# A change to a kernel

A Trainium2 kernel in raw Bass. Each change is traced through the code before it is run; then its result is given, and at the end why.

## The inputs

From the reference program:

~~~python
D_MODEL = 1024
BATCH = 1
SEQ = 256
DEPTH = 1
N_MEM = 256
MEM_HEADS = 4
MEM_HEAD_DIM = 128
MEM_WIDTH = MEM_HEADS * MEM_HEAD_DIM
GDN_HEADS = 4
GDN_HEAD_DIM = 128
GDN_WIDTH = GDN_HEADS * GDN_HEAD_DIM
GDN_CONV = 4
GDN_CHUNK = 64
CONV_WIDTH = 512
SHORT_CONV = 3
N_BRANCH = 3
N_EXPERTS = 32
TOP_K = 4
D_FF_EXPERT = 1024
SWIGLU_LIMIT = 7.0
SWIGLU_ALPHA = 1.702
MOE_BLOCK = 256
LN_EPS = 1e-5
RMS_EPS = 1e-6
DEEPNORM_ALPHA = (2 * DEPTH) ** 0.25
DEEPNORM_BETA = (8 * DEPTH) ** -0.25
IN_SPLIT_SIZES = (3 * GDN_WIDTH, GDN_HEADS, GDN_HEADS, GDN_WIDTH,
                  CONV_WIDTH, CONV_WIDTH, CONV_WIDTH, MEM_WIDTH, N_BRANCH * D_MODEL)
D_IN_PROJ = 3 * GDN_WIDTH + 2 * GDN_HEADS + GDN_WIDTH + 3 * CONV_WIDTH + MEM_WIDTH + N_BRANCH * D_MODEL
kernel_name = 'hybrid_gdn_shortconv_memxattn_moe_deepnorm'
_drawn_inputs = setup_inputs
def setup_inputs(seed: int = 0) -> dict:
    key = jax.random.key(seed)
    ks = jax.random.split(key, 24)
    f32 = jnp.float32
    L = DEPTH
    def nrm(k, shape, scale):
        return jax.random.normal(k, shape, f32) * scale
    dt = jnp.exp(jax.random.uniform(ks[7], (L, GDN_HEADS), f32, float(np.log(1e-3)), float(np.log(1e-1))))
    return {
        'x': nrm(ks[0], (BATCH, SEQ, D_MODEL), 1.0),
        'mem': nrm(ks[1], (BATCH, N_MEM, D_MODEL), 1.0),
        'ln0_g': 1.0 + nrm(ks[2], (D_MODEL,), 0.02),
        'ln0_b': nrm(ks[3], (D_MODEL,), 0.02),
        'w_in': nrm(ks[4], (L, D_MODEL, D_IN_PROJ), D_MODEL ** -0.5),
        'conv_qkv': nrm(ks[5], (L, GDN_CONV, 3 * GDN_WIDTH), GDN_CONV ** -0.5),
        'conv_mix': nrm(ks[6], (L, SHORT_CONV, CONV_WIDTH), SHORT_CONV ** -0.5),
        'a_log': jnp.log(jax.random.uniform(ks[8], (L, GDN_HEADS), f32, 1.0, 16.0)),
        'dt_bias': dt + jnp.log(-jnp.expm1(-dt)),
        'gdn_norm': 1.0 + nrm(ks[9], (L, GDN_HEAD_DIM), 0.02),
        'w_mem_kv': nrm(ks[10], (L, D_MODEL, 2 * MEM_WIDTH), D_MODEL ** -0.5),
        'w_br': nrm(ks[11], (L, N_BRANCH, GDN_WIDTH, D_MODEL), GDN_WIDTH ** -0.5),
        'w_o': nrm(ks[12], (L, D_MODEL, D_MODEL), DEEPNORM_BETA * D_MODEL ** -0.5),
        'ln1_g': 1.0 + nrm(ks[13], (L, D_MODEL), 0.02),
        'ln1_b': nrm(ks[14], (L, D_MODEL), 0.02),
        'w_router': nrm(ks[15], (L, D_MODEL, N_EXPERTS), D_MODEL ** -0.5),
        'b_router': nrm(ks[16], (L, N_EXPERTS), 0.01),
        'w_gate_up': nrm(ks[17], (L, N_EXPERTS, D_MODEL, 2 * D_FF_EXPERT), D_MODEL ** -0.5),
        'b_gate_up': nrm(ks[18], (L, N_EXPERTS, 2 * D_FF_EXPERT), 0.01),
        'w_down': nrm(ks[19], (L, N_EXPERTS, D_FF_EXPERT, D_MODEL), DEEPNORM_BETA * D_FF_EXPERT ** -0.5),
        'b_down': nrm(ks[20], (L, N_EXPERTS, D_MODEL), 0.01),
        'ln2_g': 1.0 + nrm(ks[21], (L, D_MODEL), 0.02),
        'ln2_b': nrm(ks[22], (L, D_MODEL), 0.02),
    }
def setup_inputs(seed=0):
    import zlib
    import numpy as np
    out = dict(_drawn_inputs(seed))
    spreads = {}
    factors = {'gdn_norm': 4.293,
     'b_router': 2.933,
     'b_gate_up': 8.0,
     'b_down': 8.0,
     'ln2_g': 2.751,
     'ln2_b': 2.828}
    for name, (base, spread) in spreads.items():
        noise = np.random.default_rng([zlib.crc32(name.encode()), seed]).standard_normal(out[name].shape)
        drawn = base * np.exp(spread * noise) if base else spread * noise
        out[name] = __import__('jax').numpy.asarray(drawn.astype(out[name].dtype))
    for name, factor in factors.items():
        out[name] = (out[name] * factor).astype(out[name].dtype)
    return out
~~~

## The kernel

This version passes the check below. Parts that the changes do not touch are left out, as marked.

~~~python
from contextlib import ExitStack
import concourse.bass as bass
from concourse import mybir
F32 = mybir.dt.float32
F32R = mybir.dt.float32r
I32 = mybir.dt.int32
U32 = mybir.dt.uint32
BF16 = mybir.dt.bfloat16
ALU = mybir.AluOpType
ACT = mybir.ActivationFunctionType
AX = mybir.AxisListType
P = 128
D = 1024
T = 256
NT = T // P
KD = D // P
H = 4
DH = 128
W = H * DH
NMEM = 256
CHUNK = 64
NPB = NT * H
LEVELS = 6
NE = 32
TOPK = 4
FF = 1024
CAP = 64
EXTRA = T * TOPK // CAP
ITEMS = NE + EXTRA + 1
SLOT = 4096
RAW = 3
PIECE = SLOT // 4
SPLITS = 3
EC = 6
RING = 10
ROUND = 5
ROUNDS = (NE - 2) // ROUND
TABLES = NE - 5
assert ROUND * EC % RING == 0 and ROUNDS * ROUND == NE - 2
LN_EPS = 1e-5
RMS_EPS = 1e-6
ALPHA = 2 ** 0.25
LIMIT = 7.0
SWIGLU_ALPHA = 1.702
NOT_HERE = 1000.0
BIG = 1e30
C_QKV, C_AB = 0, 3 * W
C_Z = C_AB + 2 * H
C_XC, C_GB, C_GC, C_QM = C_Z + W, C_Z + 2 * W, C_Z + 3 * W, C_Z + 4 * W
C_GL = C_Z + 5 * W
MIXER_SLOTS = (
# ... lines 52 to 55 left out
    + [("wo", 0), ("wo", W)]
)
N_MIX = len(MIXER_SLOTS)
GDN_STEPS = (
    ["scalars", "decay", "norms", "lengths", "scores", "tokens"]
    + ["lx0"] + [f"{half}{n}" for n in range(1, LEVELS) for half in ("lx", "xlx")]
    + ["kcum"]
    + [f"{half}{n}" for n in range(T // CHUNK) for half in ("vnew", "state")]
    + ["olen", "onorm"]
)
def mixer_schedule():
    order = [("memT", n) for n in range(3)] + [("prep", 0), ("memT", 3), ("prep", 1), ("prep", 2), ("ln", 0, 0)]
    order += [("km", 0), ("ln", 0, 1), ("km", 1), ("km", 2), ("km", 3)]
    order += [("hT", t, j) for t in range(NT) for j in range(2)] + [("ab", 0), ("abT", 0), ("log decay",)]
    order += [("vm", n) for n in range(NT)]
    order += [("g", "scalars"), ("qkv", 0), ("qkv", 1), ("g", "decay"), ("qkv", 2)]
    order += [("qkv", n) for n in range(3, 12)]
    g = [s for s in GDN_STEPS if s not in ("scalars", "decay", "olen", "onorm")]
    long = [(kind, n) for kind in ("z", "xc", "gc", "gb", "qm") for n in range(4)]
    order += [long.pop(0) for _ in range(2)]
    for unit in long:
        order += [unit]
        if unit not in (("xc", 0), ("xc", 2)):
            order += [("g", g.pop(0))]
        if unit[0] == "qm":
            order += [("score", unit[1])] + ([("soft", unit[1] - 1)] if unit[1] else [])
    order += [("soft", H - 1)]
    attention = [("pT", 0), ("pT", 1), ("ym", 0), ("pT", 2), ("ym", 1), ("pT", 3), ("ym", 2), ("ym", 3)]
    for n in range(KD):
        order += [("gate", 2, n)]
        order += [attention.pop(0)]
        order += [("g", s) for s in g[:2 if len(g) > KD - n else 1]]
        g = g[2 if len(g) > KD - n else 1:]
    assert not g and not attention
    for b in (2, 1, 0):
        order += [("gate", b, n) for n in range(KD)] if b < 2 else []
        for n in range(KD):
            order += [("br", b, n)]
            if b == 0:
                order += [("sum hi", n)] + ([("sum", n - 1)] if n else [])
            if b == 2:
                order += {0: [("g", "olen")], 3: [("g", "onorm")]}.get(n, [])
        order += [("sum", KD - 1)] if b == 0 else []
        order += [("ya", 0)] if b == 2 else []
    for n in range(2):
        order += [("wo", n, t) for t in range(NT)]
    order += [("ln", 1, t) for t in range(NT)]
    order += [("x1T", t, j) for t in range(NT) for j in range(2)] + [("logits", t) for t in range(NT)]
    order += [("rank", 0)]
    assert SPLITS == 3
    out, q = [], 0
    uses = {}
    for s in order:
        n = {"km": 1, "qkv": 1, "z": 1, "xc": 1, "gc": 1, "gb": 1, "qm": 1, "gate": 1}.get(s[0], 0)
        if s[0] == "br":
            n = s[2] % 2
            uses[s] = [q]
        if s[0] in ("vm", "wo"):
            n = 4 * (s[-1] == 0)
        if n:
            uses[s] = list(range(q, q + n))
            out += [("prep", m + SPLITS) for m in uses[s] if m + SPLITS < 4 * N_MIX]
            q += n
        out.append(s)
    assert q == 4 * N_MIX
    return out, uses
SCHEDULE, PIECES_OF = mixer_schedule()
NOT_UNITS = ("g", "prep", "ln", "ya", "sum hi", "sum", "soft", "log decay")
UNITS = [s for s in SCHEDULE if s[0] not in NOT_UNITS]
BANKS = 3
def hybrid_layer(nc, x, mem, ln0_g, ln0_b, w_in, conv_qkv, conv_mix, a_log, dt_bias, gdn_norm,
                 w_mem_kv, w_br, w_o, ln1_g, ln1_b, w_router, b_router, w_gate_up, b_gate_up,
                 w_down, b_down, ln2_g, ln2_b, out):
    with ExitStack() as ctx:
        def sb(name, shape, dt=F32, scope=ctx):
            return scope.enter_context(nc.sbuf_tensor(name, shape, dt))
        def sem(name):
            return ctx.enter_context(nc.semaphore(name))
        ROW_MIX = 4 * 3 * H
        ROW_NORM = ROW_MIX + 3 * H
        ROW_G = ROW_NORM + 1
        ROW_B, N_ROWS = ROW_G + KD, ROW_G + 2 * KD
        ps = [ctx.enter_context(nc.psum_tensor(f"bank{n}", [P, 512], F32)) for n in range(8)]
        class Space:
            def __init__(self, tensor, size):
                self.tensor, self.size, self.used = tensor, size, 0
            def at(self, start, *shape):
                n = 1
                for k in shape:
                    n *= k
                assert start + n <= self.size, (start + n, self.size)
                a = self.tensor[:, start:start + n]
                if len(shape) == 2:
                    a = a.rearrange("p (a b) -> p a b", b=shape[1])
                return a
            def new(self, *shape):
                a, n = self.at(self.used, *shape), 1
                for k in shape:
                    n *= k
                self.used += n
                return a
# ... lines 157 to 159 left out
        br_bc = sb("br_bc", [P, NE])
        ident = sb("ident", [P, P])
        ones = sb("ones", [P, P])
        block_upper = sb("block_upper", [P, P])
# ... lines 164 to 166 left out
        before = sb("before", [P, P])
        level_mask = sb("level_mask", [P, LEVELS, P], BF16)
        small_rows = sb("small_rows", [N_ROWS, P])
        small_cols = sb("small_cols", [P, N_ROWS])
        w_ab_hi = sb("w_ab_hi", [P, KD, 2 * H], F32R)
        w_ab_lo = sb("w_ab_lo", [P, KD, 2 * H], F32R)
# ... lines 173 to 189 left out
        EARLY = 22000
        e = Space(sb("early", [P, EARLY], scope=early), EARLY)
        R = 1024
        o_pad = e.used; qkv_pad = e.new(12, T + 3)
        squares = e.at(o_pad, 2 * H, T)
        T1, LTs = e.at(o_pad, NPB, P), [e.at(o_pad + R, NPB, P), e.at(o_pad + 2 * R, NPB, P)]
        nkcT, o_tok = e.at(o_pad, H, T), e.at(o_pad + R, NT, W)
        o_qkv = e.used; qkvT = e.new(12, T)
        blocks = e.at(o_qkv, LEVELS + 1, P)
        qT, kT, vT = qkvT[:, 0:H, :], qkvT[:, H:2 * H, :], qkvT[:, 2 * H:3 * H, :]
        kbe, vbeta = e.at(o_qkv + R, NPB, P), e.at(o_qkv + 2 * R, NPB, P)
        o_eb = e.used; expg = e.new(NPB, P)
        state, vnew = e.at(o_eb, H, DH), e.at(o_eb + W, H, DH)
        LT = e.new(NPB, P)
        kend = e.new(NPB, P)
# ... lines 205 to 207 left out
        decayT_o = e.used; decayT = e.new(NPB, P)
        yaT = e.at(decayT_o, H, T)
        o_gb = e.used; gb, xc = e.new(H, T), e.new(H, T)
        first_gates = e.at(o_gb, KD, T)
        upad_o = e.used; upad = e.new(H, T + 2)
        pT = e.at(upad_o, H, T)
        DEAD = e.used
        o_x = e.used; X, XT = e.new(NPB, P), e.new(NPB, P)
        lnp0 = e.at(o_x, 2, D)
        merged = e.at(o_x, KD, T)
        o_mem = e.used; mem_tok = e.new(NT, D)
        probs = e.at(o_mem, H, 2 * T).rearrange("p h (t m) -> p h t m", t=NT)
        gates = e.at(o_mem, KD, T)
        GATED = e.used
        act_hi, act_lo = (sb(n, [P, KD, T], F32R, early) for n in ("act_hi", "act_lo"))
        src_hi, src_lo = (sb(n, [P, KD, T], F32R, early) for n in ("src_hi", "src_lo"))
        w_ab, ab_rows = e.at(o_qkv + R, KD, 2 * H), e.at(o_qkv, T)
        w_hi, w_lo = (sb(n, [P, SPLITS, PIECE], F32R, early) for n in ("w_hi", "w_lo"))
        early.close()
        LATE = 36670
        l = Space(sb("late", [P, LATE]), LATE)
        first_slots = [l.new(SLOT) for _ in range(3)]
        bgu, bdown = l.new(512), l.new(512)
        gb_cols = l.new(2, KD)
        scratch = l.new(2, D)
        assert l.used <= DEAD
        x_slotT = l.new(4, P)
        x_tok = l.new(512)
        up1, gate1 = l.new(512), l.new(512)
# ... lines 237 to 254 left out
        late_slots = [l.new(SLOT) for _ in range(4)]
        x1T = l.at(l.used - KD * T, KD, T)
        X_COLS = [slice(2 * P * (b // 2) + b % 2, 2 * P * (b // 2 + 1), 2) for b in range(4)]
        RING_SLOTS = [raw[:, n, :] for n in range(RAW)] + first_slots + late_slots
# ... lines 259 to 263 left out
        x_in, mem_in = sem("x_in"), sem("mem_in")
        rows_in, ab_in, adt_in = sem("rows_in"), sem("ab_in"), sem("adt_in")
        lnp_in = [sem(f"lnp{n}_in") for n in range(3)]
        router_in, ebias_in = sem("router_in"), sem("ebias_in")
        piece_in = [sem(f"piece_in{n}") for n in range(4)]
# ... lines 269 to 276 left out
        bank_hi = sem("bank_hi")
        x1_added = sem("x1_added")
        consts, pads = sem("consts"), sem("pads")
        cols_turned, cols_ready = sem("cols_turned"), sem("cols_ready")
# ... lines 281 to 304 left out
        def bank_of(u):
            return unit_at[u] % BANKS
        def turn_of(u):
            return unit_at[u] // BANKS + 1
# ... lines 309 to 317 left out
        LO_ENGINE = ["dve" if q < 2 else "pool" if q % 2 == 0 or MIXER_SLOTS[q // 4][0] == "br" else "dve" for q in range(4 * N_MIX)]
        def lo_engine(q):
            return LO_ENGINE[q]
        def lo_count(q, who=None):
            return LO_ENGINE[:q + 1].count(who or LO_ENGINE[q])
        def piece_views(q):
            n, j = q // 4, q % 4
            kind = MIXER_SLOTS[n][0]
            flat, hi, lo = raw[:, n % RAW, :], w_hi[:, q % SPLITS, :], w_lo[:, q % SPLITS, :]
            if kind == "br":
                k, src = H, flat.rearrange("p (k n) -> p k n", k=H)[:, :, 2 * P * j:2 * P * (j + 1)]
            elif MIXER_SLOTS[n] == ("kv", W) or kind == "wo":
                k, src = 2, flat.rearrange("p (k n) -> p k n", k=KD)[:, 2 * j:2 * j + 2, :]
            else:
                k, src = KD, flat.rearrange("p (k n) -> p k n", k=KD)[:, :, P * j:P * (j + 1)]
            return src, hi.rearrange("p (k n) -> p k n", k=k), lo.rearrange("p (k n) -> p k n", k=k)
        def as_f32(a):
            return a.bitcast(F32)
        GP, GD, GA = {}, {}, {}
# ... lines 337 to 345 left out
        def act_gdn(act, name):
            a = nc.scalar
            if name == "decay":
                act.wait_ge(g_dve, GD["decay"])
                for n in range(2):
                    a.activation(expg[:, H * n:H * n + H, :].rearrange("p a b -> p (a b)"), ps[4 + n][:, :], ACT.Exp)
# ... lines 352 to 358 left out
            elif name == "tokens":
                act.wait_ge(g_pe, GP["tokens"])
                act.wait_ge(g_act, GA["decay"])
                for p in range(NPB):
                    ins = a.activation(kend[:, p, :], ps[4 + p // 4][:, (p % 4) * P:(p % 4 + 1) * P], ACT.Copy,
# ... lines 364 to 383 left out
        def nkcT_of(t):
            return nkcT[:, :, t * P:(t + 1) * P]
        def pt4(h):
            return pT[:, 2 * (h % 2):2 * (h % 2) + 2, :]
        def pe_gdn(pe, name):
            mm, tr = nc.tensor.matmul, nc.tensor.transpose
            def out4(n):
                return ps[4 + n // 4][:, (n % 4) * P:(n % 4 + 1) * P]
            def spread(a, t, n):
                return a[:, t, n:n + 1].broadcast_to([P, P])
            def chunk_T(a, p):
                return a[:, p % H, (p // H) * P:(p // H + 1) * P]
# ... lines 396 to 406 left out
            elif name == "norms":
                pe.wait_ge(g_dve_sq, 1)
                pe.wait_ge(g_dve, GD["decay"])
                pe.wait_ge(g_act, GA["decay"])
                for t in range(NT):
                    for n in range(2 * H):
# ... lines 413 to 488 left out
        def dve_gdn(v, name, step):
            d = nc.vector
            def flat(a):
                return a.rearrange("p a b -> p (a b)")
# ... lines 493 to 507 left out
            elif name == "norms":
                v.wait_ge(g_act, GA["decay"])
                step(d.tensor_tensor(bexp, bexp, beta, ALU.mult))
                step(d.tensor_copy(chunk_decay, expg[:, :, CHUNK - 1::CHUNK]))
# ... lines 512 to 539 left out
                def scaled(out, n, t, by):
                    by = by[:, t, :].rearrange("p (h a) -> p h a", a=1).broadcast_to([P, H, P])
                    return d.tensor_tensor(out[:, t * H:(t + 1) * H, :], ps[n][:, :].rearrange("p (h n) -> p h n", h=H), by, ALU.mult)
# ... lines 543 to 602 left out
        def wait_copied(eng, kind, count):
            units = [u for u in UNITS if u[0] == kind][:count]
            for b in range(BANKS):
                turns = [turn_of(u) for u in units if bank_of(u) == b]
                if turns:
                    eng.wait_ge(bank_free[b], max(turns))
        def prep_lo(eng, ops, q, who):
            if lo_engine(q) == who:
                src, hi, lo = piece_views(q)
                eng.wait_ge(split_hi, q + 1)
                ops.tensor_tensor(lo, src, as_f32(hi), ALU.subtract).then_inc(split_lo[who], 1)
        def slot_dma(sp, n):
            kind, c = MIXER_SLOTS[n]
# ... lines 616 to 629 left out
        def raw_spent(sp, n):
            for who in split_lo:
                sp.wait_ge(split_lo[who], lo_count(4 * n + 3, who))
        def chunk_dma(sp, c, gu, dn, dst, landed):
            if c < 4:
                src = gu[2 * P * c:2 * P * (c + 1), :].rearrange("(p k) n -> p (k n)", k=2)
            else:
                src = dn[4 * P * (c - 4):4 * P * (c - 3), :].rearrange("(p k) n -> p (k n)", k=4)
            sp.dma_start(dst, src).then_inc(landed, 16)
        RING_IN = raw_in + first_in + late_in
        MIXER_FILLS = [len(range(r or RAW, N_MIX, RAW)) if r < RAW else 0 for r in range(RING)]
        def ring_place(m, rounds=0):
            r = m % RING
            fill = m // RING + 1 + MIXER_FILLS[r]
            return RING_SLOTS[r], RING_IN[r], (rounds * (ROUND * EC // RING) + fill) * 16
        def item_places(i, rounds=0):
            return [ring_place(EC * i + c, rounds) for c in range(EC)]
        def further_places(i):
            return [(slot, landed, 16 * i + (count - 16 * (NE - 1))) for slot, landed, count in item_places(NE - 1)]
        def chunk_spent(eng, m, items=0):
            i, c = items + m // EC, m % EC
            if c == 3:
                eng.wait_ge(gu_done, i + 1)
            elif c == 5:
                eng.wait_ge(down_done, i + 1)
            else:
                eng.wait_ge(chunks_used, 4 * i + (c + 1 if c < 3 else 4))
        EARLY_CHUNKS = {15: 3, 16: 4, 17: 5}
        block = ctx.enter_context(nc.Block())
        @block.sync
        def _(sp):
            def bcast(dst, src, done):
                sp.dma_start(dst, src).then_inc(done, 16)
# ... lines 663 to 667 left out
            rows = small_rows
            sp.dma_start(rows[0:ROW_MIX, :], conv_qkv[0].rearrange("j (c p) -> (j c) p", p=P)).then_inc(rows_in, 16)
            sp.dma_start(rows[ROW_MIX:ROW_NORM, :], conv_mix[0].rearrange("j (c p) -> (j c) p", p=P)).then_inc(rows_in, 16)
            sp.dma_start(rows[ROW_NORM:ROW_G, :], gdn_norm).then_inc(rows_in, 16)
            sp.dma_start(rows[ROW_G:ROW_B, :], ln1_g[0].rearrange("(c p) -> c p", p=P)).then_inc(rows_in, 16)
            sp.dma_start(rows[ROW_B:N_ROWS, :], ln1_b[0].rearrange("(c p) -> c p", p=P)).then_inc(rows_in, 16)
            sp.dma_start(w_ab, w_in[0].rearrange("(k p) n -> p k n", p=P)[:, :, C_AB:C_AB + 2 * H]).then_inc(ab_in, 16)
            sp.dma_start(adt[:, 0, :], a_log.broadcast_to([P, H])).then_inc(adt_in, 16)
            sp.dma_start(adt[:, 1, :], dt_bias.broadcast_to([P, H])).then_inc(adt_in, 16)
# ... lines 677 to 690 left out
            for n, m in enumerate((ln1_g, ln1_b)):
                for c in range(2):
                    for q in range(2):
                        o = 512 * c + 256 * q
                        sp.dma_start(gb_cols[:, n, 4 * c + 2 * q:4 * c + 2 * q + 2],
                                     m[0, o:o + 2 * P].rearrange("(p k) -> p k", k=2)).then_inc(lnp_in[1], 16)
            for c in range(RAW):
                raw_spent(sp, N_MIX - RAW + (c - N_MIX) % RAW)
# ... lines 699 to 735 left out
        def _(pool):
            chain = [0]
            def step(ins):
                chain[0] += 1
                ins.then_inc(pool_chain, 1)
                pool.wait_ge(pool_chain, chain[0])
# ... lines 742 to 772 left out
            MASK_LEVEL = {("g", "tokens"): 0}
# ... lines 774 to 801 left out
        def _(act):
            chain = [0]
            a = nc.scalar
            def step(ins):
                chain[0] += 1
                ins.then_inc(act_chain, 1)
                act.wait_ge(act_chain, chain[0])
            def ln_root_of(n, t):
                act.wait_ge(ln_var, NT * n + t + 1)
                a.activation(ln_std[:, t:t + 1], ln_mv[:, t, 1:2], ACT.Sqrt, bias=eps_ln[:, 0:1]).then_inc(ln_root, 1)
            def bank(u, n=T):
                return ps[bank_of(u)][:, 0:n]
            def silu(n):
                act.wait_ge(conv_done, n + 1)
                a.activation(qkvT[:, n, :], qkvT[:, n, :], ACT.Silu).then_inc(silu_done, 1)
            act.wait_ge(consts, 2)
            a.copy(ln_std[:, 0:1], eps_ln)
            for s in SCHEDULE:
# ... lines 820 to 823 left out
                if kind == "prep":
# ... lines 825 to 833 left out
                    src, hi, _ = piece_views(q)
                    a.copy(hi, src).then_inc(split_hi, 1)
                elif kind == "memT":
                    a.copy(src_hi[:, 2 * s[1]:2 * s[1] + 2, :], bank(s, 512).rearrange("p (a b) -> p a b", a=2)).then_inc(bank_hi, 1)
# ... lines 838 to 919 left out
            def copy_rows(i):
                act.wait_ge(gathered, i + 1)
                a.copy(x_tok, ps[0][:, :]).then_inc(rows_copied, 1)
            def item(i):
                copy_rows(i + 1)
                act.wait_ge(gate_cut, i + 1)
                a.activation(sig1, gate1, ACT.Sigmoid, scale=SWIGLU_ALPHA).then_inc(sig_done, 1)
                act.wait_ge(hid_turned, i + 1)
                a.copy(hidT.rearrange("p a b -> p (a b)"), ps[3][:, :]).then_inc(hid_copied, 1)
                act.wait_ge(down_done, i + 1)
                a.copy(y_tok[0:64, :], ps[3][0:64, :]).then_inc(y_copied, 1)
# ... lines 931 to 941 left out
        def _(pe):
            mm = nc.tensor.matmul
            tr = nc.tensor.transpose
            def piece(q):
                pe.wait_ge(split_lo[lo_engine(q)], lo_count(q))
                _, hi, lo = piece_views(q)
                return hi, lo
            def three(o, l_hi, l_lo, r_hi, r_lo, start, stop):
                mm(o, l_hi, r_hi, start=start, stop=False)
                mm(o, l_hi, r_lo, start=False, stop=False)
                return mm(o, l_lo, r_hi, start=False, stop=stop)
            def project(s, rhs_hi, rhs_lo, c=0, nk=KD):
                hi, lo = piece(PIECES_OF[s][-1])
                for k in range(nk):
                    ins = three(ps[bank_of(s)][:, 0:T], hi[:, k, c * P:(c + 1) * P], lo[:, k, c * P:(c + 1) * P],
                                rhs_hi[:, k, :], rhs_lo[:, k, :], k == 0, k == nk - 1)
                ins.then_inc(bank_full[bank_of(s)], 1)
            def project_rows(s, lhs_hi, lhs_lo, sums=False):
                both = [s, s[:-1] + (1,)]
                for j, q in enumerate(PIECES_OF[s]):
                    hi, lo = piece(q)
                    if sums:
                        pe.wait_ge(sum_split, 2 * j + 2)
                    for t, u in enumerate(both):
                        if j == 0 and unit_at[u] >= BANKS:
                            pe.wait_ge(bank_free[bank_of(u)], turn_of(u) - 1)
                        for kk in range(2):
                            k = 2 * j + kk
                            ins = three(ps[bank_of(u)][:, :], lhs_hi[:, k, t * P:(t + 1) * P], lhs_lo[:, k, t * P:(t + 1) * P],
                                        hi[:, kk, :], lo[:, kk, :], k == 0, k == KD - 1)
                            if k == KD - 1:
                                ins.then_inc(bank_full[bank_of(u)], 1)
                    if j < 3:
                        ins.then_inc(joint_piece, 1)
            def residual(t):
                for k in range(KD):
                    ins = mm(ps[4 + 2 * t + k // 4][:, (k % 4) * P:(k % 4 + 1) * P], x1T[:, k, t * P:(t + 1) * P],
                             alpha_ident[:], start=(k % 4 == 0), stop=True, skip_group_check=True)
                ins.then_inc(x1_added, 1)
            def keep_warm(n):
                for _ in range(n):
                    mm(ps[7][:, 0:P], ident[:], ident[:], start=True, stop=True)
            pe.wait_ge(consts, 1)
            for s in SCHEDULE:
                kind = s[0]
                if kind == "g":
                    pe_gdn(pe, s[1])
                if kind in NOT_UNITS:
                    continue
                b = bank_of(s)
                bk = ps[b]
                if kind not in ("vm", "wo") and unit_at[s] >= BANKS:
                    pe.wait_ge(bank_free[b], turn_of(s) - 1)
                if kind == "memT":
                    if s[1] == 0:
                        pe.wait_ge(mem_in, 16)
                    for k in range(2):
                        for t in range(NT):
                            ins = tr(bk[:, k * T + t * P:k * T + (t + 1) * P],
                                     mem_tok[:, t, (2 * s[1] + k) * P:(2 * s[1] + k + 1) * P], ident[:])
                    ins.then_inc(bank_full[b], 1)
                elif kind == "km":
                    if s[1] == 0:
                        wait_copied(pe, "memT", 4)
                    project(s, src_hi, src_lo)
                elif kind == "vm":
                    if s[1] == 0:
                        project_rows(s, src_hi, src_lo)
                elif kind in ("hT", "x1T"):
                    t, j = s[1:]
                    if s == ("x1T", 0, 0):
                        keep_warm(12)
                    pe.wait_ge(ln_done, t + 1 if kind == "hT" else NT + t + 1)
                    for k in range(4):
                        ins = tr(bk[:, k * P:(k + 1) * P], hx[:, t, (4 * j + k) * P:(4 * j + k + 1) * P], ident[:])
                    ins.then_inc(bank_full[b], 1)
                elif kind == "ab":
                    pe.wait_ge(rows_in, 80)
                    tr(ps[3][:, 0:N_ROWS], small_rows[:, :], ident[0:N_ROWS, 0:N_ROWS]).then_inc(cols_turned, 1)
                    wait_copied(pe, "hT", 4)
                    pe.wait_ge(ab_split, 2)
                    for k in range(KD):
                        ins = three(bk[0:2 * H, 0:T], w_ab_hi[:, k, :], w_ab_lo[:, k, :], act_hi[:, k, :], act_lo[:, k, :],
                                    k == 0, k == KD - 1)
                    ins.then_inc(bank_full[b], 1)
                elif kind == "abT":
                    pe.wait_ge(bank_free[bank_of(("ab", 0))], turn_of(("ab", 0)))
                    for t in range(NT):
                        ins = tr(bk[:, t * 2 * H:(t + 1) * 2 * H], ab_rows[0:2 * H, t * P:(t + 1) * P], ident[0:2 * H, 0:2 * H])
                    ins.then_inc(bank_full[b], 1)
                elif kind in ("qkv", "z", "xc", "gc", "gb", "qm", "gate"):
                    project(s, act_hi, act_lo)
                elif kind == "score":
                    wait_copied(pe, "qm", s[1] + 1)
                    for t in range(NT):
                        ins = mm(bk[:, t * T:(t + 1) * T], qm[:, s[1], t * P:(t + 1) * P], kmT[:, s[1], :],
                                 start=True, stop=True)
                    ins.then_inc(bank_full[b], 1)
                elif kind == "pT":
                    pe.wait_ge(att_p, s[1] + 1)
                    for m in range(2):
                        for t in range(NT):
                            ins = tr(bk[:, m * T + t * P:m * T + (t + 1) * P], probs[:, s[1], t, m * P:(m + 1) * P], ident[:])
                    ins.then_inc(bank_full[b], 1)
                elif kind == "ym":
# ... lines 1047 to 1080 left out
            def gather():
                for t in range(NT):
                    for c in range(2):
                        ins = mm(ps[0][64 * c:64 * c + 64, :], onehot[:, t, :], hx[:, t, 512 * c:512 * (c + 1)],
                                 start=(t == 0), stop=(t == NT - 1))
                ins.then_inc(gathered, 1)
            def turn_tokens(i):
                pe.wait_ge(rows_copied, i + 1)
                for b in range(4):
                    ins = tr(ps[0][:, b * P:(b + 1) * P], x_tok[:, X_COLS[b]], ident[:])
                ins.then_inc(x_turned, 1)
            def bias():
                for c in range(2):
                    for n in range(2):
                        rows = slice(NE * (2 * n + c), NE * (2 * n + c + 1))
                        mm(ps[1 + n][64 * c:64 * c + 64, :], e_row[rows, :], bgu[rows, :], start=True, stop=False)
# ... lines 1097 to 1124 left out
            def turn_ranks(i):
                pe.wait_ge(sc_copied, i)
                for t in range(NT):
                    tr(ps[3][0:NE, t * P:(t + 1) * P], ranks[:, t, 0:NE], ident[:])
                for t in range(NT):
                    ins = tr(ps[3][0:NE, T + t * P:T + (t + 1) * P], weights[:, t, 0:NE], ident[:])
                ins.then_inc(r_cols, 1)
            def first_of_further():
                pe.wait_ge(r_turned, 1)
                mm(ps[3][0:NE, 0:1], before[0:NE, 0:NE], ext[0:NE, :], start=True, stop=True)
                mm(ps[3][:, 1:2], ones[0:NE, :], ext[0:NE, :], start=True, stop=True)
                for t in range(NT):
                    for c in range(2):
                        r = 2 * t + c
                        ins = mm(ps[3][NE * r:NE * (r + 1), P:2 * P], weights[:, t, 0:NE], ident[:], start=True, stop=True)
                ins.then_inc(r_cols, 1)
# ... lines 1141 to 1156 left out
            def turn_hidden(i):
                pe.wait_ge(hid_done, i + 1)
                for c in range(4):
                    ins = tr(ps[3][:, c * P:(c + 1) * P], h_tok[:, c:4 * P:4], ident[:])
                ins.then_inc(hid_turned, 1)
            def down(i, places):
                pe.wait_ge(hid_copied, i + 1)
                for q in range(2):
                    slot, landed, count = places[4 + q]
                    pe.wait_ge(landed, count)
                    w = slot.rearrange("p (k n) -> p k n", k=4)
                    for kk in range(4):
                        for c in range(2):
                            ins = mm(ps[3][64 * c:64 * c + 64, :], hidT[:, kk, 64 * q:64 * q + 64],
                                     w[:, kk, c * 512:(c + 1) * 512], start=(q == 0 and kk == 0),
                                     stop=(q == 1 and kk == 3))
                    ins.then_inc(chunks_used if q < 1 else down_done, 1)
            def turn_scatter(i):
                pe.wait_ge(y_copied, 2 * i + 2)
                for t in range(NT):
                    ins = tr(ps[3][:, t * P:(t + 1) * P], onehot_w[:, t, :], ident[:])
                ins.then_inc(sc_turned, 1)
            def scatter_tile(t, done=None):
                for c in range(2):
                    ins = mm(ps[4 + 2 * t + c][:, :], scatter[64 * c:64 * c + 64, t * P:(t + 1) * P],
                             y_tok[64 * c:64 * c + 64, :], start=False, stop=True, skip_group_check=True)
                    if done is not None:
                        ins.then_inc(done, 1)
            def scatter_add(i):
                pe.wait_ge(sc_copied, i + 1)
                for t in range(NT):
                    scatter_tile(t)
# ... lines 1189 to 1198 left out
            def item(i, places, tables=False):
                gate_up(i, places, tables=tables)
                scatter_add(i - 1)
                turn_hidden(i)
                turn_tokens(i + 1)
                down(i, places)
# ... lines 1205 to 1215 left out
            for t in range(NT):
                ins = tr(ps[0][:, t * P:(t + 1) * P], onehot_w[:, t, :], ident[:])
            ins.then_inc(sc_turned, 1)
            pe.wait_ge(sc_copied, n_items)
# ... lines 1220 to 1223 left out
        def _(v):
            d = nc.vector
            chain = [0]
            def step(ins):
                chain[0] += 1
                ins.then_inc(dve_chain, 1)
                v.wait_ge(dve_chain, chain[0])
            def half_stats(t, c):
                return d.bn_stats(ln_stats[t][c], hx[:, t, 512 * c:512 * c + 512])
            def variance(t):
                d.bn_aggr(ln_mv[:, t, :], tiny.at(12 * t, 12)).then_inc(ln_var, 1)
            def normalise(n, t, params=None):
                xt = hx[:, t, :]
                v.wait_ge(ln_root, NT * n + t + 1)
                step(d.reciprocal(ln_rstd[:, t:t + 1], ln_std[:, t:t + 1]))
                v.wait_ge(ln_var, NT * n + t + 1)
                if params is None:
                    ins = d.tensor_scalar(xt, xt, ln_mv[:, t, 0:1], ln_rstd[:, t:t + 1], ALU.subtract, ALU.mult)
                else:
                    step(d.scalar_tensor_tensor(out=xt, in0=xt, scalar=ln_mv[:, t, 0:1], in1=params[:, 0, :],
                                                op0=ALU.subtract, op1=ALU.mult))
                    ins = d.scalar_tensor_tensor(out=xt, in0=xt, scalar=ln_rstd[:, t:t + 1], in1=params[:, 1, :],
                                                 op0=ALU.mult, op1=ALU.add)
                ins.then_inc(ln_done, 1)
                v.wait_ge(ln_done, NT * n + t + 1)
            hi_parts = 0
            for s in SCHEDULE:
                kind = s[0]
                if kind == "g":
                    dve_gdn(v, s[1], step)
                    continue
                if kind == "prep":
                    prep_lo(v, d, s[1], "dve")
                    continue
                if kind == "ln":
                    n, t = s[1:]
                    if n == 0:
                        if t == 0:
                            v.wait_ge(x_in, 16)
                            v.wait_ge(lnp_in[0], 32)
                        step(half_stats(t, 0))
                        step(half_stats(t, 1))
                        variance(t)
                        normalise(0, t, lnp0)
                        if t == 1:
                            v.wait_ge(ab_in, 16)
                            step(d.tensor_copy(w_ab_hi[:], w_ab))
                            d.tensor_tensor(w_ab_lo[:], w_ab, as_f32(w_ab_hi[:]), ALU.subtract).then_inc(ab_split, 2)
                    elif t == 1:
                        normalise(1, t)
                    continue
                if kind == "ya":
                    v.wait_ge(ya_hi, 1)
                    d.tensor_tensor(src_lo[:, 0:H, :], yaT, as_f32(src_hi[:, 0:H, :]), ALU.subtract).then_inc(ya_split, 1)
                    continue
                if kind == "log decay":
                    v.wait_ge(ab_act, 2)
                    step(d.tensor_tensor(t_c, t_c, t_b, ALU.add))
# ... lines 1282 to 1284 left out
                    ins.then_inc(g_dve_scal, 1)
                    continue
                if kind == "soft":
                    h = s[1]
                    v.wait_ge(bank_free[bank_of(("score", h))], turn_of(("score", h)))
                    step(d.reciprocal(s_rec[:, h, :], s_sum[:, h, :]))
                    for t in range(NT):
                        ins = d.tensor_scalar(probs[:, h, t, :], probs[:, h, t, :], s_rec[:, h, t:t + 1], None, ALU.mult)
                    ins.then_inc(att_p, 1)
                    continue
                if kind == "sum":
                    c = s[1]
                    v.wait_ge(sum_hi, c + 1)
                    d.tensor_tensor(act_lo[:, c, :], merged[:, c, :], as_f32(act_hi[:, c, :]), ALU.subtract).then_inc(sum_split, 1)
                    continue
                if kind == "sum hi":
                    continue
                bk = ps[bank_of(s)]
                free = bank_free[bank_of(s)]
                def full():
                    v.wait_ge(bank_full[bank_of(s)], turn_of(s))
                if kind in ("memT", "hT", "ym"):
                    hi_parts += 1
                    v.wait_ge(bank_hi, hi_parts)
                    if kind == "memT":
                        hi, lo = (p[:, 2 * s[1]:2 * s[1] + 2, :] for p in (src_hi, src_lo))
                        src = bk[:, :].rearrange("p (a b) -> p a b", a=2)
                    elif kind == "hT":
                        t, j = s[1:]
                        hi, lo = (p[:, 4 * j:4 * j + 4, t * P:(t + 1) * P] for p in (act_hi, act_lo))
                        src = bk[:, :].rearrange("p (a b) -> p a b", b=P)
                    else:
                        hi, lo = (p[:, s[1], :] for p in (src_hi, src_lo))
                        src = bk[:, 0:T]
                    d.tensor_tensor(lo, src, as_f32(hi), ALU.subtract).then_inc(free, 1)
                elif kind == "qkv":
                    c = s[1]
                    v.wait_ge(bank_free[bank_of(s)], turn_of(s))
                    o = qkvT[:, c, :]
                    step(d.tensor_scalar(o, qkv_pad[:, c, 0:T], small_cols[:, c:c + 1], None, ALU.mult))
                    for j in range(1, 4):
                        ins = d.scalar_tensor_tensor(out=o, in0=qkv_pad[:, c, j:j + T], scalar=small_cols[:, 12 * j + c:12 * j + c + 1],
                                                     in1=o, op0=ALU.mult, op1=ALU.add)
                        if j < 3:
                            step(ins)
                    ins.then_inc(conv_done, 1)
                    if c == 11:
                        v.wait_ge(silu_done, 12)
                        d.tensor_tensor(squares, qkvT[:, 0:2 * H, :], qkvT[:, 0:2 * H, :], ALU.mult).then_inc(g_dve_sq, 1)
                elif kind == "ab":
                    v.wait_ge(cols_turned, 1)
                    d.tensor_copy(small_cols[:], ps[3][:, 0:N_ROWS]).then_inc(cols_ready, 1)
                    v.wait_ge(cols_ready, 1)
                    full()
                    d.tensor_copy(ab_rows[0:2 * H, :], bk[0:2 * H, 0:T]).then_inc(free, 1)
                elif kind == "abT":
                    full()
                    v.wait_ge(adt_in, 32)
                    ab = bk[:, 0:NT * 2 * H].rearrange("p (t n) -> p t n", t=NT)
                    for t in range(NT):
                        step(d.tensor_tensor(pre_g[:, t, :], ab[:, t, 0:H], adt[:, 1, :], ALU.add))
                    d.tensor_copy(beta, ab[:, :, H:2 * H]).then_inc(free, 1)
                    v.wait_ge(free, turn_of(s))
                    step(d.tensor_scalar(t_a, pre_g, -1.0, None, ALU.mult))
                    d.tensor_tensor(t_b, t_a, pre_g, ALU.min).then_inc(ab_dve, 1)
# ... lines 1350 to 1356 left out
                elif kind == "gb":
# ... lines 1358 to 1360 left out
                    o = xc[:, c, :]
                    step(d.tensor_scalar(o, upad[:, c, 0:T], small_cols[:, ROW_MIX + c:ROW_MIX + c + 1], None, ALU.mult))
                    for j in range(1, 3):
                        step(d.scalar_tensor_tensor(out=o, in0=upad[:, c, j:j + T], scalar=small_cols[:, ROW_MIX + 4 * j + c:ROW_MIX + 4 * j + c + 1],
                                                    in1=o, op0=ALU.mult, op1=ALU.add))
                    v.wait_ge(bank_free[bank_of(s)], turn_of(s))
# ... lines 1367 to 1443 left out
            def expert_row(i):
                return d.tensor_scalar(e_row, part_iota[:, 0:CAP], ids[:, bass.ds(i, 1)], None,
                                       ALU.is_equal)
            def one_hots(i):
                for t in range(NT):
                    ins = d.tensor_scalar(onehot[:, t, :], slot_iota[:, 0:CAP], ranks[:, t, bass.ds(i, 1)], None, ALU.is_equal)
                ins.then_inc(onehots, 1)
            def weighted_one_hots(i):
                for t in range(NT):
                    d.tensor_scalar(onehot_w[:, t, :], slot_iota, ranks[:, t, bass.ds(i, 1)],
                                    weights[:, t, bass.ds(i, 1)], ALU.is_equal, ALU.mult)
            def over_slots(n):
                a = gb_cols[:, n, :].rearrange("p (c b a) -> p b c a", c=2, a=1)
                return a.broadcast_to([P, 4, 2, CAP])
            def copy_tokens(i):
                v.wait_ge(x_turned, i + 1)
                slots = x_slotT.rearrange("p b (c n) -> p b c n", c=2)
                d.tensor_tensor(slots, ps[0][:, :].rearrange("p (b c n) -> p b c n", b=4, c=2), over_slots(0),
                                ALU.mult).then_inc(tokens_cut, 1)
                v.wait_ge(tokens_cut, i + 1)
                d.tensor_tensor(slots, slots, over_slots(1), ALU.add).then_inc(tokens_in, 1)
            def hidden(i):
                v.wait_ge(gate_done, i + 1)
                d.tensor_scalar(gate1, ps[1][:, :], LIMIT, None, ALU.min).then_inc(gate_cut, 1)
                v.wait_ge(sig_done, i + 1)
                d.tensor_tensor(gate1, gate1, sig1, ALU.mult).then_inc(gate_sig, 1)
                v.wait_ge(gu_done, i + 1)
                d.tensor_scalar(up1, ps[2][:, :], LIMIT, -LIMIT, ALU.min, ALU.max).then_inc(up_cut, 1)
                v.wait_ge(gate_sig, i + 1)
                v.wait_ge(up_cut, i + 1)
                d.scalar_tensor_tensor(out=h_tok, in0=up1, scalar=1.0, in1=gate1, op0=ALU.add, op1=ALU.mult).then_inc(hid_done, 1)
            def copy_y(i):
                v.wait_ge(down_done, i + 1)
                d.tensor_copy(y_tok[64:128, :], ps[3][64:128, :]).then_inc(y_copied, 1)
            def copy_scatter(i):
                v.wait_ge(sc_turned, i + 1)
                d.tensor_copy(scatter, ps[3][:, 0:T]).then_inc(sc_copied, 1)
# ... lines 1481 to 1486 left out
            weighted_one_hots(0)
            v.wait_ge(lnp_in[1], 128)
            copy_tokens(0)
            one_hots(1)
# ... lines 1491 to 1494 left out
            def item(i, tables=None):
                one_hots(i + 1)
                copy_scatter(i - 1)
                weighted_one_hots(i)
                if tables is not None:
                    tables()
                hidden(i)
                expert_row(i + 1)
                copy_tokens(i + 1)
                copy_y(i)
# ... lines 1505 to 1530 left out
            d.tensor_copy(scatter, ps[0][:, 0:T]).then_inc(sc_copied, 1)
            v.wait_ge(lnp_in[2], 32)
            for t in range(NT):
                for c in range(2):
                    v.wait_ge(half_done, 2 * t + c + 1)
                    ins = d.bn_stats(ln_stats[t][c], ps[4 + 2 * t + c][:, :])
                step(ins)
                d.bn_aggr(ln_mv[:, t, :], tiny.at(12 * t, 12)).then_inc(ln_var, 1)
            for t in range(NT):
                v.wait_ge(ln_var, NT * 2 + t + 1)
# ... lines 1541 to 1548 left out
_INS = ['x', 'mem', 'ln0_g', 'ln0_b', 'w_in', 'conv_qkv', 'conv_mix', 'a_log', 'dt_bias', 'gdn_norm',
        'w_mem_kv', 'w_br', 'w_o', 'ln1_g', 'ln1_b', 'w_router', 'b_router', 'w_gate_up', 'b_gate_up',
        'w_down', 'b_down', 'ln2_g', 'ln2_b']
_OUTS = [((1, T, D), 'float32')]
def kernel(**inputs):
# ... lines 1554 to 1559 left out
    for name in _INS:
        a = _np.ascontiguousarray(inputs[name])
        arrays[f"in_{name}_dram"] = a
        args.append(nc.dram_tensor(f"in_{name}_dram", a.shape, _mybir.dt.from_np(a.dtype), kind="ExternalInput").ap())
    for i, (shape, dtype) in enumerate(_OUTS):
        dt = _mybir.dt.from_np(_np.dtype(dtype))
        args.append(nc.dram_tensor(f"out_{i}_dram", shape, dt, kind="ExternalOutput").ap())
# ... lines 1567 to 1570 left out
~~~

## The check

Each version is built for the chip and then run in the instruction-level simulator with its race detector on. The run must end, and the outputs must be finite and agree with the reference within bounds. A version can fail by a data race, a semaphore race, a deadlock, NaN or inf, wrong values, a read of memory that it has not written, or a refusal by the build. The simulator fills memory that was never written with NaN and refuses most reads of bytes that still belong to an earlier tile.

## Change 1, to the kernel above

~~~diff
--- before.py
+++ after.py
@@ -65,11 +65,12 @@
 )
 def mixer_schedule():
     order = [("memT", n) for n in range(3)] + [("prep", 0), ("memT", 3), ("prep", 1), ("prep", 2), ("ln", 0, 0)]
-    order += [("km", 0), ("ln", 0, 1), ("km", 1), ("km", 2), ("km", 3)]
-    order += [("hT", t, j) for t in range(NT) for j in range(2)] + [("ab", 0), ("abT", 0), ("log decay",)]
+    order += [("km", 0), ("ln", 0, 1), ("km", 1), ("km", 2), ("cols",), ("km", 3)]
     order += [("vm", n) for n in range(NT)]
-    order += [("g", "scalars"), ("qkv", 0), ("qkv", 1), ("g", "decay"), ("qkv", 2)]
-    order += [("qkv", n) for n in range(3, 12)]
+    order += [("hT", t, j) for t in range(NT) for j in range(2)]
+    order += [("qkv", 0), ("qkv", 1), ("ab", 0), ("qkv", 2), ("abT", 0), ("log decay",), ("qkv", 3)]
+    order += [("g", "scalars"), ("qkv", 4), ("qkv", 5), ("g", "decay")]
+    order += [("qkv", n) for n in range(6, 12)]
     g = [s for s in GDN_STEPS if s not in ("scalars", "decay", "olen", "onorm")]
     long = [(kind, n) for kind in ("z", "xc", "gc", "gb", "qm") for n in range(4)]
     order += [long.pop(0) for _ in range(2)]
@@ -120,7 +121,7 @@
     assert q == 4 * N_MIX
     return out, uses
 SCHEDULE, PIECES_OF = mixer_schedule()
-NOT_UNITS = ("g", "prep", "ln", "ya", "sum hi", "sum", "soft", "log decay")
+NOT_UNITS = ("g", "prep", "ln", "ya", "sum hi", "sum", "soft", "log decay", "cols")
 UNITS = [s for s in SCHEDULE if s[0] not in NOT_UNITS]
 BANKS = 3
 def hybrid_layer(nc, x, mem, ln0_g, ln0_b, w_in, conv_qkv, conv_mix, a_log, dt_bias, gdn_norm,
@@ -986,6 +987,9 @@
                 kind = s[0]
                 if kind == "g":
                     pe_gdn(pe, s[1])
+                if kind == "cols":
+                    pe.wait_ge(rows_in, 80)
+                    tr(ps[3][:, 0:N_ROWS], small_rows[:, :], ident[0:N_ROWS, 0:N_ROWS]).then_inc(cols_turned, 1)
                 if kind in NOT_UNITS:
                     continue
                 b = bank_of(s)
@@ -1016,8 +1020,6 @@
                         ins = tr(bk[:, k * P:(k + 1) * P], hx[:, t, (4 * j + k) * P:(4 * j + k + 1) * P], ident[:])
                     ins.then_inc(bank_full[b], 1)
                 elif kind == "ab":
-                    pe.wait_ge(rows_in, 80)
-                    tr(ps[3][:, 0:N_ROWS], small_rows[:, :], ident[0:N_ROWS, 0:N_ROWS]).then_inc(cols_turned, 1)
                     wait_copied(pe, "hT", 4)
                     pe.wait_ge(ab_split, 2)
                     for k in range(KD):
@@ -1260,10 +1262,10 @@
                     if n == 0:
                         if t == 0:
                             v.wait_ge(x_in, 16)
-                            v.wait_ge(lnp_in[0], 32)
                         step(half_stats(t, 0))
                         step(half_stats(t, 1))
                         variance(t)
+                        v.wait_ge(lnp_in[0], 32)
                         normalise(0, t, lnp0)
                         if t == 1:
                             v.wait_ge(ab_in, 16)
@@ -1296,6 +1298,11 @@
                     c = s[1]
                     v.wait_ge(sum_hi, c + 1)
                     d.tensor_tensor(act_lo[:, c, :], merged[:, c, :], as_f32(act_hi[:, c, :]), ALU.subtract).then_inc(sum_split, 1)
+                    continue
+                if kind == "cols":
+                    v.wait_ge(cols_turned, 1)
+                    d.tensor_copy(small_cols[:], ps[3][:, 0:N_ROWS]).then_inc(cols_ready, 1)
+                    v.wait_ge(cols_ready, 1)
                     continue
                 if kind == "sum hi":
                     continue
@@ -1332,9 +1339,6 @@
                         v.wait_ge(silu_done, 12)
                         d.tensor_tensor(squares, qkvT[:, 0:2 * H, :], qkvT[:, 0:2 * H, :], ALU.mult).then_inc(g_dve_sq, 1)
                 elif kind == "ab":
-                    v.wait_ge(cols_turned, 1)
-                    d.tensor_copy(small_cols[:], ps[3][:, 0:N_ROWS]).then_inc(cols_ready, 1)
-                    v.wait_ge(cols_ready, 1)
                     full()
                     d.tensor_copy(ab_rows[0:2 * H, :], bk[0:2 * H, 0:T]).then_inc(free, 1)
                 elif kind == "abT":
~~~

### Trace

1. The diff, hunk by hunk.
- `mixer_schedule`: a new entry `("cols",)` goes before `("km", 3)`. `vm` now precedes the four `hT`. `("qkv", 0)` and `("qkv", 1)` now precede `("ab", 0)`, with `qkv 2` before `abT` and `qkv 3` before `g scalars`. `g decay` follows `qkv 5`.
- `NOT_UNITS` gains `"cols"`, so it takes no bank turn.
- PE: the transpose of `small_rows` into `ps[3]`, with its `rows_in` wait and `cols_turned` increment, moves from `ab` to `cols`. `wait_copied(pe, "hT", 4)` and the `ab_split` wait stay in `ab`.
- DVE `ln`: the `lnp_in[0]` wait moves from before the statistics to just before `normalise`, for both t.
- DVE: the copy of `ps[3]` into `small_cols`, with both waits, moves from `ab` to `cols`.

2. Unit numbers, in `UNITS` order: memT 0..3, km 4..7, vm 8..9, hT 10..13, qkv0 14, qkv1 15, ab 16, qkv2 17, abT 18, qkv3 19. Banks are the number mod 3, turns the number // 3 + 1. hT(0,0) is bank 1 turn 4, hT(0,1) bank 2 turn 4, hT(1,0) bank 0 turn 5 and hT(1,1) bank 1 turn 5. qkv0 is bank 2 turn 5, qkv1 bank 0 turn 6, ab bank 1 turn 6, qkv2 bank 2 turn 6. In the old order hT was 8..11, ab 12, and qkv0 16.

3. The `cols` entry. Does `small_cols` exist before its first printed reader? PE waits `rows_in` for 80, which is five DMAs of 16. It then transposes and increments `cols_turned`; DVE waits 1, copies, increments `cols_ready` and waits for it. The DVE convolution of qkv0 reads `small_cols` later in the same queue. The read is covered. `ps[3]` is outside the three rotating banks, and the copy is a 4-byte PSUM read by VectorE, which is legal. How ACT and Pool treat the kind `cols` is in omitted lines.

4. The `ln` wait. `half_stats` reads `hx`, and `v.wait_ge(x_in, 16)` remains at t = 0. `lnp0` is first read inside `normalise`, after the moved wait. At t = 1 the same count of 32 is already met. This hunk closes.

5. `vm` before `hT`. It reads `src_hi` and `src_lo`. km0 on the same PE queue already ran `wait_copied(pe, "memT", 4)`. Units 8 and 9 wait for the bank turns of units 5 and 6, km1 and km2. These precede them in every schedule, so neither a cycle nor a missing operand shows here.

6. What does qkv0 wait for now? Its PE branch is only `project(s, act_hi, act_lo)`. Ahead of it stands `pe.wait_ge(bank_free[b], turn_of(s) - 1)`: bank 2, turn 4, meaning hT(0,1) was evacuated. Inside `project`, `piece(q)` waits on `split_lo`.

km uses pieces 0..3 and vm 4..7, so qkv0 uses piece 8. `lo_engine(8)` is "pool" if its slot is even-numbered work outside the first two pieces, and 8 is even. Its `("prep", 8)` is emitted ahead of vm, because vm's pieces bring prep 7..10. That piece can be split before any `hT` copy, and it proves nothing about `act_*`.

7. Who writes what qkv0 reads? `rhs_hi[:, k, :]` spans all 256 tokens. Columns 128..255 of `act_hi` and `act_lo` come from hT(1,0) for k 0..3 and hT(1,1) for k 4..7. DVE writes the low part with `d.tensor_tensor(lo, src, as_f32(hi), ALU.subtract).then_inc(free, 1)`, after `bank_hi`. The increments that certify these writes are bank 0 turn 5 and bank 1 turn 5.

Does PE wait for either before qkv0? Its hT(1,0) waits for bank 0 turn 4 (vm 1), and its hT(1,1) waits for bank 1 turn 4, which is hT(0,0). qkv0 waits for bank 2 turn 4. None of these is turn 5 of bank 0 or bank 1.

The sole `wait_copied(pe, "hT", 4)` is in `ab`, now unit 16, after two projections. In the old order `ab` came before every `qkv`, so its wait covered them all.

8. Could program order close it? PE issues the transposes of hT(1,1) and goes straight to qkv0's matmuls. ACT and DVE must still read that PSUM bank and write SBUF. The Trainium skill's architecture overview says that engines run in parallel and are ordered only through semaphores. PE's own order says nothing of DVE's subtraction. So the PE reads of `act_lo[:, k, 128:256]`, and of `act_hi` likewise, are unordered with their writes. qkv1 (unit 15) waits for bank 0 turn 5, which covers hT(1,0) but not hT(1,1), so it has the same fault for k 4..7.

9. A second place: aliasing in the reordered region. `w_ab, ab_rows = e.at(o_qkv + R, KD, 2 * H), e.at(o_qkv, T)` puts `ab_rows` on exactly `qkvT[:, 0, :]`. `w_ab` lies in chunk 4, read at ln(0,1) before qkv4 writes there, so it is unharmed.

`ab_rows[0:8, :]` is now written by DVE after qkv0's convolution result already stands there. On partitions 0..7 the first q channel chunk is overwritten by the ab projection. The in-place `silu(0)` on ACT touches the same bytes, and DVE's `ab` waits only for `bank_full`, not for `silu_done`. Where ACT issues `silu(0)` is in omitted lines. If it is unordered with DVE's write, this is another race; if it is ordered, it is a plain overwrite. Either way, the q values are spoiled on every schedule.

10. Deadlock check: no added wait needs a later entry of the shared schedule. PE and DVE both meet `cols` between km2 and km3, and qkv2 needs qkv0's bank while abT needs `ab` itself. The printed lines show no cycle.

11. Ranking. The earliest fault is qkv0 reading token tile 1 of `act_hi`/`act_lo` with no wait for hT(1,0) and hT(1,1); the missing ordering does not depend on the timing. The overwrite of `qkvT[:, 0, :]` comes later and would give wrong values even without a race report. An unwritten read at qkv0 is possible if PE outruns DVE, but it has the same missing wait as its cause. The forecast is a data race in SBUF, reported before any output is compared.

Verdict before the run: it fails with a data race (chance of passing: 2 in 100).

### Result

The version failed with a data race.

~~~text
RaceCondition: Single-core race (core 0)
READ(act_hi) without proper synchronization with prior op WRITE(act_hi) which is Activation instruction #27, but this READ is only synchronized with Activation instructions through #26.
Prior Instruction I-770 : ACT TensorCopy wait:S[bank_full0]>=5 out=[dt.float32r@act_hi_set+128:[[2048, 128], [256, 4], [1, 128]]] in=[dt.float32@bank0_set:[[512, 128], [1, 512]]]  update:S[bank_hi]++1
Current Instruction I-1601 :  PE Matmult wait:S[split_lo_pool]>=4 out=[dt.float32@bank2_set:[[512, 128], [1, 256]]] in=[dt.float32r@act_hi_set:[[2048, 128], [1, 256]], dt.float32r@w_hi_set+2048:[[3072, 128], [1, 128]]] start_tensor_calc=True stop_tensor_calc=False tile_size=(128, 128) tile_position=(0, 0) 
~~~

## Trying a fix

Step 7 found this: the message's WRITE is ACT's `bank_hi` copy of hT(1,0), bank 0 turn 5; its READ is qkv0's matmul into bank 2, waiting on `split_lo_pool` 4, piece 8. Step 9's overwrite of `qkvT[:, 0, :]` by `ab_rows` needs another home.

~~~diff
--- before.py
+++ after.py
@@ -223,5 +223,5 @@
         act_hi, act_lo = (sb(n, [P, KD, T], F32R, early) for n in ("act_hi", "act_lo"))
         src_hi, src_lo = (sb(n, [P, KD, T], F32R, early) for n in ("src_hi", "src_lo"))
-        w_ab, ab_rows = e.at(o_qkv + R, KD, 2 * H), e.at(o_qkv, T)
+        w_ab, ab_rows = e.at(o_qkv + R, KD, 2 * H), e.at(o_qkv + 11 * T, T)
         w_hi, w_lo = (sb(n, [P, SPLITS, PIECE], F32R, early) for n in ("w_hi", "w_lo"))
         early.close()
@@ -1021,5 +1021,4 @@
                     ins.then_inc(bank_full[b], 1)
                 elif kind == "ab":
-                    wait_copied(pe, "hT", 4)
                     pe.wait_ge(ab_split, 2)
                     for k in range(KD):
@@ -1033,4 +1032,6 @@
                     ins.then_inc(bank_full[b], 1)
                 elif kind in ("qkv", "z", "xc", "gc", "gb", "qm", "gate"):
+                    if s == ("qkv", 0):
+                        wait_copied(pe, "hT", 4)
                     project(s, act_hi, act_lo)
                 elif kind == "score":
~~~

Before qkv0, PE now waits for turns 5, 5 and 4 of banks 0, 1 and 2, which certify all four hT copies; ab follows in PE order. `ab_rows` moves to chunk 11, which qkv11 writes only after DVE has waited for abT's transposes. No space is added. The remaining risk is an omitted Pool or ACT line that uses chunk 11 early or relied on the old order of the schedule. Chance of passing: 84 in 100.

The patched version passed the check.

The run confirms that, with both repairs in, the simulator reports no fault; the patched version was not run on a chip. The wait before `qkv0` cures the reported race, at the price that k 0..3 cannot start before `hT(1,1)` is copied. Neither the move of `ab_rows` to chunk 11 nor the removal of the wait in `ab` was tested alone. By the printed lines `expg`, filled at `decay`, could hold `ab_rows` instead; left-out lines could use those bytes earlier.

## Why change 1 failed

The deciding rule, from the Trainium skill's architecture overview, is that engines are ordered only by semaphores. In the passing kernel `ab`, with its `hT` wait, stood ahead of every `qkv` and covered them all; it also wrote `ab_rows` before any convolution result stood there. DVE increments `bank_free` after waiting `bank_hi`, so the wait covers both `act_hi` and `act_lo`. A chip would be exposed to stale operands too.

The trace in hindsight. The forecast was right, and by the reported cause. Steps 2, 7 and 8 decided it, and they hold on a recount. One clause goes too far: step 9 says that the q values are spoiled "on every schedule". If `silu(0)` is unordered with DVE's write, it may read before that write and write after it, which keeps q and spoils `ab_rows` instead. The message settles the `act_hi` race for `hT(1,0)`; the `act_lo` half, `hT(1,1)` and `qkv1` follow from the code, but no run reported them.

Step 9's second fault, `ab_rows` on `qkvT[:, 0, :]`, follows from the printed DVE order; its effect was not run. The patched version lacks it, since it places `ab_rows` on chunk 11, which `qkv11` fills after `abT` has been read. Where ACT issues `silu(0)` rested on left-out lines, as did ACT's and Pool's handling of `cols`.

To carry over. When a schedule entry is moved, list the waits its branch held for later readers and the scratch it aliases. Then check that each consumer now ahead of it still stands behind a wait for its producers, its own or one earlier in its queue, and that the scratch overlaps no bytes that were written earlier and are still to be read.
